# A change to a kernel

A Trainium2 kernel in raw Bass for eight cores. Each change is traced through the code before it is run; then its result is given, and at the end why.

## The inputs

From the reference program:

~~~python
D_MODEL = 2048
BATCH = 4
SEQ = 2048
DEPTH = 1
DEC_BATCH = 128
DEC_SEQ = 4
N_META = 16
CONV_W = 4
D_LRU = D_MODEL
LRU_HEADS = 16
LRU_HEAD_DIM = D_LRU // LRU_HEADS
LRU_C = 8.0
D_SSD = D_MODEL
SSD_HEAD_DIM = 64
SSD_HEADS = D_SSD // SSD_HEAD_DIM
SSD_GROUPS = 4
SSD_STATE = 128
SSD_CHUNK = 128
D_BC = SSD_GROUPS * SSD_STATE
D_CONV_SSD = D_SSD + 2 * D_BC
D_MIX = D_LRU + D_SSD
D_IN_PROJ = 2 * D_LRU + D_SSD + D_CONV_SSD + SSD_HEADS
D_FF = 4 * D_MODEL
EPS = 1e-6
def setup_inputs(seed: int = 0) -> dict:
    key = jax.random.key(seed)
    ks = jax.random.split(key, 32)
    f32 = jnp.float32
    def nrm(k, shape, scale):
        return jax.random.normal(k, shape, f32) * scale
    a0 = jax.random.uniform(ks[10], (DEPTH, D_LRU), f32, 0.9, 0.999)
    s = a0 ** (1.0 / LRU_C)
    lru_lambda = jnp.log(s) - jnp.log1p(-s)
    dt0 = jnp.exp(jax.random.uniform(ks[14], (DEPTH, SSD_HEADS), f32, np.log(1e-3), np.log(1e-1)))
    dt_bias = dt0 + jnp.log(-jnp.expm1(-dt0))
    return {
        "x_prompt": nrm(ks[0], (BATCH, SEQ, D_MODEL), 1.0),
        "x_sample": nrm(ks[1], (DEC_BATCH, DEC_SEQ, D_MODEL), 1.0),
        "state_lru_h": nrm(ks[2], (DEPTH, DEC_BATCH, D_LRU), 0.5),
        "state_lru_conv": nrm(ks[3], (DEPTH, DEC_BATCH, CONV_W - 1, D_LRU), 1.0),
        "state_ssd": nrm(ks[4], (DEPTH, DEC_BATCH, SSD_HEADS, SSD_HEAD_DIM, SSD_STATE), 0.1),
        "state_ssd_conv": nrm(ks[5], (DEPTH, DEC_BATCH, CONV_W - 1, D_CONV_SSD), 1.0),
        "meta_tokens": nrm(ks[6], (N_META, D_MODEL), 1.0),
        "g_mix": 1.0 + nrm(ks[7], (DEPTH, D_MODEL), 0.02),
        "w_in": nrm(ks[8], (DEPTH, D_MODEL, D_IN_PROJ), D_MODEL ** -0.5),
        "conv_lru_w": nrm(ks[9], (DEPTH, CONV_W, D_LRU), CONV_W ** -0.5),
        "conv_lru_b": nrm(ks[11], (DEPTH, D_LRU), 0.02),
        "lru_wa": nrm(ks[12], (DEPTH, LRU_HEADS, LRU_HEAD_DIM, LRU_HEAD_DIM), LRU_HEAD_DIM ** -0.5),
        "lru_ba": nrm(ks[13], (DEPTH, LRU_HEADS, LRU_HEAD_DIM), 0.02),
        "lru_wx": nrm(ks[15], (DEPTH, LRU_HEADS, LRU_HEAD_DIM, LRU_HEAD_DIM), LRU_HEAD_DIM ** -0.5),
        "lru_bx": nrm(ks[16], (DEPTH, LRU_HEADS, LRU_HEAD_DIM), 0.02),
        "lru_lambda": lru_lambda,
        "g_lru_out": 1.0 + nrm(ks[17], (DEPTH, D_LRU), 0.02),
        "conv_ssd_w": nrm(ks[18], (DEPTH, CONV_W, D_CONV_SSD), CONV_W ** -0.5),
        "conv_ssd_b": nrm(ks[19], (DEPTH, D_CONV_SSD), 0.02),
        "dt_bias": dt_bias,
        "a_log": jnp.log(jax.random.uniform(ks[20], (DEPTH, SSD_HEADS), f32, 1.0, 16.0)),
        "d_skip": 1.0 + nrm(ks[21], (DEPTH, SSD_HEADS), 0.1),
        "g_ssd_out": 1.0 + nrm(ks[22], (DEPTH, D_SSD), 0.02),
        "w_out": nrm(ks[23], (DEPTH, D_MIX, D_MODEL), D_MIX ** -0.5),
        "g_mlp": 1.0 + nrm(ks[24], (DEPTH, D_MODEL), 0.02),
        "w_up": nrm(ks[25], (DEPTH, D_MODEL, D_FF), D_MODEL ** -0.5),
        "w_down": nrm(ks[26], (DEPTH, D_FF, D_MODEL), D_FF ** -0.5),
        "g_final": 1.0 + nrm(ks[27], (D_MODEL,), 0.02),
    }
~~~

## The kernel

This version passes the check below. Parts that the changes do not touch are left out, as marked.

~~~python
import numpy as np
import concourse.bass as bass
import concourse.mybir as mybir
from concourse.bass_utils import run_bass_kernel_spmd
from contextlib import ExitStack
F32 = mybir.dt.float32
BF16 = mybir.dt.bfloat16
AF = mybir.ActivationFunctionType
ALU = mybir.AluOpType
MUL, ADD, SUB = ALU.mult, ALU.add, ALU.subtract
D = 2048
NPRE = 1040
# ... lines 13 to 16 left out
C_CSW, C_CSB, C_GSSD, C_DSK, C_DTB, C_ALOG, C_FLAG, C_GFIN, NCOLS = 176, 272, 296, 312, 328, 329, 330, 336, 352
PW, TW = 347, 364
PT = [(0, PW), (PW, PW), (2 * PW, NPRE - 2 * PW)]
MT = [(0, TW), (TW, TW), (2 * TW, TW)]
TT = [(0, TW), (TW, TW), (2 * TW, NU - 2 * TW)]
# ... lines 22 to 27 left out
def round_list(part):
    if part == 0:
        return [(k, 0, t) for k in "PM" for t in ("B", 0, 1)] + [("DP", 0, 0), ("DM", 0, 0)] + \
               [(k, 0, t) for t in (2, 3) for k in "PM"] + [("M", 0, "C")]
    z = [("Z", part - 1, j) for j in range(4)]
    if part < 4:
        return z + [(k, part, t) for t in ("B", 0, 1, 2, 3) for k in "PM"] + [("M", part, "C")]
# ... lines 35 to 37 left out
ROUNDS = [round_list(p) for p in range(6)]
JOBS = [[(key, ti) for key in r for ti in range(3)] for r in ROUNDS]
ORDER = [key for r in ROUNDS for key in r]
HEAD0 = 12
def slab_key(key):
    kind, g, t = key
    return ("x" if kind in "PM" else kind, g, t)
SLAB_ORDER, LAST_USE, CONV_AFTER, CONV_NO, P_NO, M_NO = [], {}, {}, {}, {}, {}
for _i, _key in enumerate(ORDER):
# ... lines 47 to 51 left out
    if _key[0] == "P":
        P_NO[_key] = len(P_NO)
    if _key[0] == "M":
        M_NO[_key] = len(M_NO)
# ... lines 56 to 64 stand in the diff
PRE_N = [None] + [[12 + (11 * c) // 3 for c in range(9)]] * 3 + [[12 + 9 * (c // 2) + 4 * (c % 2) for c in range(9)]]
POST_N = [None] + [[n + 2 for n in PRE_N[1]]] * 3 + [[n + 2 for n in PRE_N[4]]]
SEG_N = [None] + [[9] + [n + 1 for n in PRE_N[p][:-1]] for p in range(1, 5)]
EXP_N = [None] + [[n + (1 - n) % 3 for n in SEG_N[p]] for p in range(1, 5)]
# ... lines 69 to 77 left out
def w_tile(k):
    kind, g, t = SLAB_ORDER[k]
# ... lines 80 to 86 left out
    return {"B": 64 + g, "C": 68 + g}.get(t, 48 + 4 * g + (t if t in (0, 1, 2, 3) else 0))
def ssd_channel(g, t):
    return {"B": 16 + g, "C": 20 + g}.get(t, 4 * g + (t if t in (0, 1, 2, 3) else 0))
# ... lines 90 to 92 left out
    def ev(self, *name):
        self.n += self.step
        self.at[name] = self.n
        return self.handle, self.step
class Waits:
    def __init__(self, engine):
        self.engine, self.seen = engine, {}
    def wait_ge(self, sem, *name):
        if self.engine is None or sem is None:
            return
        value = sem.at[name]
        if self.seen.get(sem, 0) < value:
            self.seen[sem] = value
            self.engine.wait_ge(sem.handle, value)
# ... lines 107 to 120 left out
def build():
    nc = bass.Bass("TRN2", target_bir_lowering=False)
    def din(name, shape, dt=F32):
        return nc.dram_tensor(name, list(shape), dt, kind="ExternalInput").ap()
    def dout(name, shape, dt=F32):
        return nc.dram_tensor(name, list(shape), dt, kind="ExternalOutput").ap()
# ... lines 127 to 153 left out
    with ExitStack() as st:
        NAR = 106400
        arena_t = st.enter_context(nc.sbuf_tensor("arena", [128, NAR], BF16))
# ... lines 157 to 164 left out
        PE, AC, DV, PO = sem("pe_done"), sem("act_done"), sem("dve_done"), sem("pool_done")
# ... lines 166 to 185 left out
        def stage(pe, act, dve, pool, sp):
# ... lines 187 to 194 left out
            with nc.Block() as block:
                @block.tensor
                def _(e):
                    pe(e, Waits(e))
                @block.scalar
                def _(e):
                    act(e, Waits(e))
                @block.vector
                def _(e):
                    dve(e, Waits(e))
                @block.gpsimd
                def _(e):
                    pool(e, Waits(e))
                @block.sync
                def _(e):
                    sp(e, Waits(e))
        class Arena:
            def __init__(self):
                self.off = 0
            def alloc(self, shape, dt):
                n = int(np.prod(shape[1:]))
                nb = n * (2 if dt == F32 else 1)
                off = (self.off + 31) // 32 * 32
                assert off + nb <= NAR, ("arena overflow", off, nb)
                v = arena_t[:, off:off + nb]
                if dt == F32:
                    v = v.bitcast(F32)
                if shape[0] < 128:
                    v = v[0:shape[0]]
                if len(shape) == 3:
                    v = v.rearrange("p (a b) -> p a b", a=shape[1])
                elif len(shape) == 4:
                    v = v.rearrange("p (a b c) -> p a b c", a=shape[1], b=shape[2])
                self.off = off + nb
                return v
            def alloc2(self, shape, dt):
                return [self.alloc(shape, dt) for _ in range(2)]
        A = Arena()
        cols = A.alloc([128, NCOLS], F32)
# ... lines 234 to 249 left out
        PH_BASE = A.off
# ... lines 251 to 258 left out
        def const_pool(e, w):
# ... lines 260 to 262 left out
            for name, t_, n in (("idb", ident_b, 128), ("idf", ident_f, 32)):
                e.memset(t_, 1.0).then_inc(*PO.ev(name, 0))
                w.wait_ge(PO, name, 0)
                e.affine_select(out=t_, in_=t_, pattern=[[-1, n]], compare_op=ALU.is_equal, fill=0.0, base=0,
                                channel_multiplier=1).then_inc(*PO.ev(name, 1))
            e.memset(mask, 1.0).then_inc(*PO.ev("mk", 0))
            w.wait_ge(PO, "mk", 0)
            e.affine_select(out=mask, in_=mask, pattern=[[1, 128]], compare_op=ALU.is_ge, fill=0.0, base=0,
                            channel_multiplier=-1).then_inc(*PO.ev("mk", 1))
            e.memset(mask_s, 1.0).then_inc(*PO.ev("ms", 0))
            w.wait_ge(PO, "ms", 0)
            e.affine_select(out=ms3, in_=ms3, pattern=[[4, 16], [1, 4]], compare_op=ALU.is_ge, fill=0.0, base=0,
                            channel_multiplier=-1).then_inc(*PO.ev("ms", 1))
            w.wait_ge(PO, "ms", 1)
            e.affine_select(out=ms3, in_=ms3, pattern=[[-4, 16], [0, 4]], compare_op=ALU.is_ge, fill=0.0, base=0,
                            channel_multiplier=1).then_inc(*PO.ev("ms", 2))
            e.memset(seqmask, 1.0).then_inc(*PO.ev("sq", 0))
            w.wait_ge(PO, "sq", 0)
            e.affine_select(out=seqmask, in_=seqmask, pattern=[[-4, 16]], compare_op=ALU.is_ge, fill=0.0, base=0,
                            channel_multiplier=1).then_inc(*PO.ev("sq", 1))
            w.wait_ge(PO, "sq", 1)
            e.affine_select(out=seqmask, in_=seqmask, pattern=[[4, 16]], compare_op=ALU.is_ge, fill=0.0, base=3,
                            channel_multiplier=-1).then_inc(*PO.ev("sq", 2))
        def const_act(e, w):
            w.wait_ge(C_IN, "cols")
            e.activation(out=cneg, in_=cols[:, C_LAM:C_LAM + 16], func=AF.Exp, scale=-1.0).then_inc(*AC.ev("cn0"))
            e.activation(out=acol, in_=cols[0:32, C_ALOG:C_ALOG + 1], func=AF.Exp).then_inc(*AC.ev("ac0"))
            w.wait_ge(AC, "cn0")
            e.activation(out=cneg, in_=cneg, func=AF.Ln, bias=1.0, scale=1.0).then_inc(*AC.ev("cn1"))
# ... lines 292 to 301 left out
        A.off = PH_BASE
        wsl = [A.alloc([128, 16, 128], BF16) for _ in range(NSLAB)]
        YB = A.off
        ybuf = A.alloc([128, 16, NU], F32)
        MISC = A.off
        A.off = YB
        xnP = A.alloc([128, 16, NPRE], BF16)
        xnM = A.alloc([128, 16, NM], BF16)
        urP = A.alloc2([128, 1044], BF16)
# ... lines 311 to 316 left out
        MISC_END = A.off
        tailst = A.alloc2([128, 67], F32)
        LB = A.off
        xsP = A.alloc([128, 4, 3 * PW], BF16)
        BsP = A.alloc([128, 3 * PW], BF16)
# ... lines 322 to 327 stand in the diff
        xlm = A.alloc([128, NM], BF16)
        ram, iim, mm = (A.alloc([128, NM], F32) for _ in range(3))
        gl = A.alloc2([128, NU], BF16)
        gw = [A.alloc([128, 2, 128], BF16) for _ in range(3)]
        LRU_SMALL = A.off
        hsfin = A.alloc([128, 16, 16], F32)
# ... lines 334 to 340 stand in the diff
        rs = A.alloc2([128, TW], F32)
        dtw = A.alloc([128, 16, 32], BF16)
        A.off = XB
        dtT, dA, acum = (A.alloc([32, NPRE + NU], F32) for _ in range(3))
# ... lines 345 to 347 left out
        A.off = XB
# ... lines 349 to 358 left out
        uo = [A.alloc([128, 4, 128], BF16) for _ in range(NUO)]
# ... lines 360 to 364 left out
        CH_END = A.off
# ... lines 366 to 370 left out
        SAMPLES_END = A.off
        A.off = XB
        stb = [A.alloc([128, 16, 128], F32) for _ in range(3)]
        stT = [A.alloc([128, 2048], BF16) for _ in range(3)]
# ... lines 375 to 378 left out
        assert A.off <= CH_END, (A.off, CH_END)
        A.off = XB
        uS = A.alloc([128, 16, NU], BF16)
        US_END = A.off
        A.off = LB
        uL = A.alloc([128, 16, NU], BF16)
        assert A.off <= LRU_SMALL
        A.off = US_END
        assert US_END <= XB + 3 * 4096 + 3 * 2048
        usq_s = A.alloc([128, 16, 64], BF16)
        rstd_s = A.alloc([128, 4, 64], F32)
        S6 = A.off
        A.off = MISC
# ... lines 392 to 394 left out
        sqf = [A.alloc([128, HNU], F32) for _ in range(NSQ)]
        assert A.off <= MISC_END
        hpT, hbuf = uS, uL
        A.off = S6
        wsl += [A.alloc([128, 16, 128], BF16) for _ in range(NSLAB)]
# ... lines 400 to 402 left out
        sqb = [t[:, 0:HNU].bitcast(BF16) for t in yt6]
        def evac_engine(key):
            return DV if key[0] == "P" and key[1] < 4 else AC
        def bank3(b0, width):
# ... lines 407 to 412 stand in the diff
                return BsP if t == "B" else xsP[:, t, :]
            return Bs[g % 2] if t == "B" else Cs[g % 2] if t == "C" else xs[g % 2][:, t, :]
        def samples_of(u):
            return u[:, 1028:1140].rearrange("p (s j) -> p s j", j=7)
# ... lines 417 to 433 left out
        def pe_job(e, w, key, ti):
            kind = key[0]
            xn, tiles, shift = (xnP, PT, 0) if kind in ("P", "DP") else (xnM, MT, 0) if kind == "M" else (uS, TT, 0) if kind == "O" else (xnM, TT, 4)
# ... lines 437 to 449 left out
            else:
                w.wait_ge(DV, "xn", ti if xn is xnP else 3 + min(2, ti + (1 if shift else 0)))
            ps.wait_free(w, ti)
            ps.hold(ti, evac_engine(key), "ev", *key, 0 if ti < 2 else 1)
            for kc in range(16):
                i = e.matmul(out, lhsT=wt[:, kc, :], rhs=xn[:, kc, c0:c0 + n], start=kc == 0, stop=kc == 15)
            i.then_inc(*PE.ev("L", *key, ti))
        def pe_conv(e, w, key):
            kind, g, t = key
            d = dg[CONV_NO[key] % 2]
            w.wait_ge(PO, "dg", *key)
            w.wait_ge(evac_engine(key), "ev", *key, 1)
            for ti in range(3):
                ps.wait_free(w, 3 + ti)
                ps.hold(3 + ti, AC, "cv", *key)
                bk = ps_all[:, 3 + ti, :]
                if kind == "P":
                    c0, n = PT[ti]
                    u = urP[P_NO[key] % 2]
# ... lines 469 to 474 left out
                if kind == "M" and ti == 2:
                    w.wait_ge(PO, "ux", *key)
                    for k in range(4):
                        i = e.matmul(by_seq(bk[:, n:n + 64]), lhsT=d[:, k, :], rhs=samples_of(u)[:, :, k:k + 4], start=k == 0, stop=k == 3)
            i.then_inc(*PE.ev("cv", *key))
        def pe_gate(e, w, kind, h, which):
            tiles, xl = (PT, xlp) if kind == "P" else (TT, xlm)
            w.wait_ge(GW_IN[h % 3], "gw", h)
            w.wait_ge(AC, "cv", kind, 4, h)
            for ti, (c0, n) in enumerate(tiles):
# ... lines 485 to 488 left out
        def pe_dt_turns(e, w, step):
            if step == 0:
                w.wait_ge(DV, "wM")
                for b in (6, 7):
                    ps.wait_free(w, b)
                    ps.hold(b, DV, "tokm", b - 6)
                    for cc in range(4):
                        c0 = NPRE + 128 * (4 * (b - 6) + cc)
                        for x, src in enumerate((dtT, dA, acum)):
# ... lines 498 to 504 left out
            for c, (c0, q) in enumerate(PCH):
# ... lines 506 to 509 left out
        def pe_first_b(e, w, g):
            for b, cs in ((3, (1, 2, 3, 4)), (4, (5, 6, 7, 8)), (5, (0,))):
                ps.wait_free(w, b)
                ps.hold(b, AC, "bt9", g, b)
                w.wait_ge(AC, "cv", "P", g, "B")
# ... lines 515 to 518 left out
        def pe_first_x(e, w, g, c):
# ... lines 520 to 523 left out
            w.wait_ge(AC, "cv", "P", g, 3)
# ... lines 525 to 527 left out
        def pe_first_state(e, w, g, c):
# ... lines 529 to 535 left out
            e.matmul(ps_all[:, 5, :], lhsT=Bt9[0:q, c, :], rhs=xw[c % 2][0:q, :], start=c == 0, stop=c == 8).then_inc(*PE.ev("sup", g, c))
# ... lines 537 to 548 left out
        def pe_chunk_pre(e, w, g, c, before):
# ... lines 550 to 555 left out
            if c == 0:
                w.wait_ge(AC, "cv", "M", g, "C")
# ... lines 558 to 587 left out
        def pe_decode(e, w, m):
# ... lines 589 to 592 left out
            if x == 0:
                w.wait_ge(SX_IN[q % 3], "stT", q)
                w.wait_ge(PO, "st", 3)
                for ch in range(16):
                    i = e.matmul(ps_all[:, b, 4 * ch:4 * ch + 4], lhsT=stT[q % 3][:, 128 * ch:128 * ch + 128], rhs=Cs_s[:, ch // 4, 4 * q:4 * q + 4], start=True, stop=True)
            else:
                w.wait_ge(DV, "Bm", q)
                for j in range(4):
                    ch = 4 * (x - 1) + j
                    i = e.matmul(ps_all[:, b, 128 * j:128 * j + 128], lhsT=xw_s[:, 128 * ch:128 * ch + 128], rhs=Bm[q % 2][:, 128 * (x - 1):128 * x], start=True, stop=True)
            i.then_inc(*PE.ev("dec", m))
        def pe_samples_ssq(e, w):
# ... lines 605 to 607 left out
            for ch in range(16):
                i = e.matmul(ps_all[:, 6, 64 * (ch // 4):64 * (ch // 4) + 64], lhsT=ones_b, rhs=usq_s[:, ch, :], start=ch % 4 == 0, stop=ch % 4 == 3)
            i.then_inc(*PE.ev("ussq_s"))
        def pe_lru_ssq(e, w, h):
            w.wait_ge(AC, "sqb", h)
            for ti, (t0, nt) in enumerate(TT):
# ... lines 614 to 618 left out
        def mix_pe(e, w):
            for t in range(3):
                pe_sums(e, w, t, range(16))
            for p in range(6):
                for n, (key, ti) in enumerate(JOBS[p]):
                    pe_job(e, w, key, ti)
# ... lines 625 to 631 stand in the diff
                            pe_gate(e, w, "M", 15, n - 1)
                        if n - 2 in LSQ_N:
                            pe_lru_ssq(e, w, LSQ_N[n - 2])
                    if p in (0, 5):
# ... lines 636 to 639 left out
                    if n in POST_N[p]:
                        pe_chunk_post(e, w, p - 1, POST_N[p].index(n), SSQ_N[p].get(n - 2))
                    if n in PRE_N[p]:
                        pe_chunk_pre(e, w, p - 1, PRE_N[p].index(n), SSQ_N[p].get(n))
# ... lines 644 to 647 left out
                    if p == 4 and n >= HEAD0:
# ... lines 649 to 651 left out
                        if i == 3:
                            pe_conv(e, w, ("P", 4, h))
                        if i in (4, 5):
                            pe_gate(e, w, "P", h, i - 4)
# ... lines 656 to 668 left out
        def act_rstd(e, w, t):
# ... lines 670 to 672 left out
            if t >= 2:
                w.wait_ge(DV, "xn", t - 2)
            e.activation(out=r, in_=ps_all[:, 6 + t % 2, 0:n], func=AF.Ln, bias=epsc[:, 0:1], scale=1.0 / D).then_inc(*AC.ev("ln", t))
            w.wait_ge(AC, "ln", t)
            e.activation(out=r, in_=r, func=AF.Exp, scale=-0.5).then_inc(*AC.ev("rs", t))
        def act_evac(e, w, key, piece):
            kind, g, t = key
            w.wait_ge(PE, "L", *key, 1 + piece)
            if kind == "M":
                u, m = urM[M_NO[key] % 2], M_NO[key]
                if m >= 2:
                    w.wait_ge(PE, "cv", *M_ORDER[m - 2])
                if piece == 0:
                    i = e.copy(out=u[:, 0:2 * TW].rearrange("p (b t) -> p b t", b=2), in_=ps_all[:, 0:2, 0:TW])
                else:
                    e.copy(out=u[:, 2 * TW:1028], in_=ps_all[:, 2, 0:300])
                    e.copy(out=samples_of(u)[:, :, 3:7], in_=by_seq(ps_all[:, 2, 300:364]))
                    if m >= 2:
                        w.wait_ge(TL_OUT[m % 2], "tail", m - 2)
# ... lines 692 to 698 stand in the diff
                    i = e.copy(out=u[:, 3 + 2 * PW:3 + NPRE], in_=ps_all[:, 2, 0:NPRE - 2 * PW])
            elif kind == "O":
                if piece == 0:
                    i = e.copy(out=ybuf[:, t, 0:2 * TW].rearrange("p (b t) -> p b t", b=2), in_=ps_all[:, 0:2, 0:TW])
                else:
                    i = e.copy(out=ybuf[:, t, 2 * TW:NU], in_=ps_all[:, 2, 0:NU - 2 * TW])
            elif kind in "ZG":
                if kind == "Z":
                    dst, func = zs[:, t, :], AF.Silu
                    if g:
                        w.wait_ge(DV, "ya", g - 1, 8)
                        w.wait_ge(PO, "st", g - 1)
# ... lines 711 to 718 left out
            else:
                wd, c0, n = (PW, 0, NPRE) if kind == "DP" else (TW, NPRE, NU)
                w.wait_ge(DV, "xn", 5)
                bias = cols[0:32, C_DTB:C_DTB + 1]
                if piece == 0:
                    i = e.activation(out=dtT[:, c0:c0 + 2 * wd].rearrange("p (b t) -> p b t", b=2), in_=ps_all[0:32, 0:2, 0:wd], func=AF.Exp, bias=bias, scale=1.0)
# ... lines 725 to 730 stand in the diff
            wd = PW if kind == "P" else TW
            if g == 4:
                if kind == "P":
                    dst = xlp
                    if t:
                        w.wait_ge(DV, "q", "P", t - 1)
# ... lines 737 to 740 left out
                e.activation(out=thirds(dst, wd), in_=bank3(3, wd), func=AF.Identity, bias=cols[:, C_CLB + t:C_CLB + t + 1], scale=1.0).then_inc(*AC.ev("cv", *key))
                return
            ch = ssd_channel(g, t)
            if kind == "P" and g:
                w.wait_ge(PE, "sup", g - 1, 8)
            if kind == "M" and g >= 2:
                w.wait_ge(DV, "ya", g - 2, 8)
                w.wait_ge(PO, "st", g - 2)
            e.activation(out=thirds(dst_of(key), wd), in_=bank3(3, wd), func=AF.Silu, bias=cols[:, C_CSB + ch:C_CSB + ch + 1], scale=1.0).then_inc(*AC.ev("cv", *key))
        def act_dt_log(e, w):
            for k in ("DP", "DM"):
                w.wait_ge(AC, "ev", k, 0, 0, 1)
            e.activation(out=dtT, in_=dtT, func=AF.Ln, bias=1.0, scale=1.0).then_inc(*AC.ev("dtl"))
        def act_dt_decay(e, w):
            w.wait_ge(DV, "dbias")
            for c, (c0, q) in enumerate(PCH):
                i = e.activation(out=dA[:, c0:c0 + q], in_=acum[:, c0:c0 + q], func=AF.Exp, bias=dbias[:, c:c + 1], scale=-1.0)
            i.then_inc(*AC.ev("wP"))
            for c in range(8):
                c0 = NPRE + 128 * c
                i = e.activation(out=dA[:, c0:c0 + 128], in_=acum[:, c0:c0 + 128], func=AF.Exp, bias=acum[:, c0 + 127:c0 + 128], scale=-1.0)
            i.then_inc(*AC.ev("wM"))
            e.activation(out=decs, in_=acum[:, NPRE:NPRE + 1024].rearrange("p (c t) -> p c t", c=8)[:, :, 127], func=AF.Exp).then_inc(*AC.ev("decs"))
            c0 = NPRE + SQ0
# ... lines 765 to 800 left out
        def act_chunk_rstd(e, w, g, c):
            w.wait_ge(AC, "ssq", g, c)
            e.activation(out=ssq, in_=ssq, func=AF.Ln, bias=epsc[:, 0:1], scale=1.0 / 512).then_inc(*AC.ev("uln", g, c))
            w.wait_ge(AC, "uln", g, c)
            e.activation(out=ssq, in_=ssq, func=AF.Exp, scale=-0.5).then_inc(*AC.ev("urs", g, c))
# ... lines 806 to 808 left out
        def act_samples_rstd(e, w):
            w.wait_ge(PE, "ussq_s")
            e.activation(out=rstd_s, in_=ps_all[:, 6, 0:256].rearrange("p (g t) -> p g t", g=4), func=AF.Ln, bias=epsc[:, 0:1], scale=1.0 / 512).then_inc(*AC.ev("rs_s", 0))
            w.wait_ge(AC, "rs_s", 0)
            e.activation(out=rstd_s, in_=rstd_s, func=AF.Exp, scale=-0.5).then_inc(*AC.ev("rs_s", 1))
# ... lines 814 to 818 left out
        def act_lru_rstd(e, w):
            w.wait_ge(PE, "lssq", 15)
            e.activation(out=rstdL[:, 0:2 * TW].rearrange("p (b t) -> p b t", b=2), in_=ps_all[:, 3:5, 0:TW], func=AF.Ln, bias=epsc[:, 0:1], scale=1.0 / D)
            e.activation(out=rstdL[:, 2 * TW:NU], in_=ps_all[:, 5, 0:NU - 2 * TW], func=AF.Ln, bias=epsc[:, 0:1], scale=1.0 / D).then_inc(*AC.ev("lnL"))
            w.wait_ge(AC, "lnL")
            e.activation(out=rstdL, in_=rstdL, func=AF.Exp, scale=-0.5).then_inc(*AC.ev("rsL"))
# ... lines 825 to 845 left out
        def act_gate(e, w, kind, h, which):
            n, wd = (NPRE, PW) if kind == "P" else (NU, TW)
            dst = ((rap, iip) if kind == "P" else (ram, iim))[which]
            bias = (hba, hbx)[which][:, h:h + 1]
# ... lines 850 to 852 left out
            e.activation(out=thirds(dst, wd), in_=bank3(3, wd), func=AF.Tanh, bias=bias, scale=0.5).then_inc(*AC.ev("gate", kind, h, which))
        def act_decay(e, w, kind, h):
            r = rap[:, 0:NPRE] if kind == "P" else ram[:, 0:NU]
            w.wait_ge(AC, "gate", kind, h, 0)
            e.activation(out=r, in_=r, func=AF.Exp, bias=hc[:, h:h + 1], scale=hc[:, h:h + 1]).then_inc(*AC.ev("a", kind, h))
        def act_root(e, w, kind, h):
            m = mp[:, 0:NPRE] if kind == "P" else mm[:, 0:NU]
            w.wait_ge(DV, "aa", kind, h)
            e.activation(out=m, in_=m, func=AF.Sqrt, bias=1.0, scale=-1.0).then_inc(*AC.ev("root", kind, h))
        def mix_act(e, w):
# ... lines 863 to 866 left out
            for p in range(6):
                for n, (key, ti) in enumerate(JOBS[p]):
                    if evac_engine(key) is AC and ti:
# ... lines 870 to 882 left out
                        if n in LSQ_N:
                            act_lru_square(e, w, LSQ_N[n])
                        continue
                    if n in RSTD_N[p]:
# ... lines 887 to 893 stand in the diff
                            act_dt_log(e, w)
                        if key == ("M", 0, 3) and ti == 2:
                            act_dt_decay(e, w)
                        continue
                    act_first(e, w, p - 1, n)
                    if n in POST_N[p]:
                        act_chunk_post(e, w, p - 1, POST_N[p].index(n))
                    if n - 1 in POST_N[p][:8]:
                        act_chunk_square(e, w, p - 1, POST_N[p].index(n - 1))
                    if n in PRE_N[p]:
                        act_chunk_pre(e, w, p - 1, PRE_N[p].index(n), SSQ_N[p].get(n))
                    if p == 4 and n == LAST_SSQ_N:
                        act_chunk_ssq(e, w, 3, 7)
                    if p == 4 and n >= HEAD0:
# ... lines 908 to 910 left out
                        if i == 3:
                            act_conv(e, w, ("P", 4, h))
                        if i in (4, 5):
                            act_gate(e, w, "P", h, i - 4)
                        if i == 5:
                            if h:
                                act_decay(e, w, "M", h - 1)
                            act_decay(e, w, "P", h)
                        if i == 8:
# ... lines 920 to 922 left out
                            act_root(e, w, "P", h)
# ... lines 924 to 928 left out
        def dve_xn(e, w, t, kcs):
            c0, n = XT[t]
            dst = xnP if t < 3 else xnM
            for kc in kcs:
                w.wait_ge(AC, "rs", t)
                i = e.scalar_tensor_tensor(out=dst[:, kc, c0:c0 + n], in0=xst[t % 3][:, kc, 0:n], scalar=cols[:, C_GMIX + kc:C_GMIX + kc + 1], in1=rs[t % 2][:, 0:n], op0=MUL, op1=MUL)
                if kc == 15:
                    i.then_inc(*DV.ev("xn", t))
        def dve_evac(e, w, key, piece):
# ... lines 938 to 944 stand in the diff
                i = e.tensor_copy(out=u[:, 3 + 2 * PW:3 + NPRE], in_=ps_all[:, 2, 0:NPRE - 2 * PW])
            i.then_inc(*DV.ev("ev", *key, piece))
        def dve_dt(e, w):
            w.wait_ge(AC, "dtl")
            e.tensor_scalar(out=dA, in0=dtT, scalar1=acol[:, 0:1], scalar2=None, op0=MUL).then_inc(*DV.ev("dA"))
            w.wait_ge(DV, "dA")
            for c0, q in PCH + [(NPRE + 128 * c, 128) for c in range(8)]:
                i = e.tensor_tensor_scan(out=acum[:, c0:c0 + q], data0=ones_f[0:32, 0:q], data1=dA[:, c0:c0 + q], initial=0.0, op0=MUL, op1=ADD)
            c0 = NPRE + SQ0
            a3, d3 = by_seq(acum[:, c0:c0 + 64]), by_seq(dA[:, c0:c0 + 64])
            e.tensor_copy(out=a3[:, :, 0], in_=d3[:, :, 0]).then_inc(*DV.ev("sc", 0))
            for t in range(1, 4):
                w.wait_ge(DV, "sc", t - 1)
                e.tensor_tensor(out=a3[:, :, t], in0=a3[:, :, t - 1], in1=d3[:, :, t], op=ADD).then_inc(*DV.ev("sc", t))
            w.wait_ge(DV, "sc", 3)
            e.tensor_tensor(out=d3, in0=a3[:, :, 3:4].to_broadcast([32, 16, 4]), in1=a3, op=SUB).then_inc(*DV.ev("sd"))
            e.tensor_copy(out=dbias[:, 8:9], in_=acum[:, NPRE - 1:NPRE]).then_inc(*DV.ev("db", 8))
            for c in range(7, -1, -1):
# ... lines 963 to 965 left out
                if c:
                    i = e.tensor_tensor(out=dbias[:, c:c + 1], in0=dbias[:, c + 1:c + 2], in1=last, op=ADD)
                else:
                    i = e.scalar_tensor_tensor(out=dbias[:, 0:1], in0=dbias[:, 1:2], scalar=cols[0:32, C_FLAG:C_FLAG + 1], in1=last, op0=MUL, op1=ADD)
                i.then_inc(*(DV.ev("db", c) if c else DV.ev("dbias")))
        def dve_dt_weights(e, w):
            w.wait_ge(AC, "wP")
            e.tensor_tensor(out=dA[:, 0:16], in0=dA[:, 0:16], in1=dtT[:, 0:16], op=MUL)
            e.scalar_tensor_tensor(out=dA[:, 16:NPRE], in0=dA[:, 16:NPRE], scalar=cols[0:32, C_FLAG:C_FLAG + 1], in1=dtT[:, 16:NPRE], op0=MUL, op1=MUL).then_inc(*DV.ev("wP"))
            w.wait_ge(AC, "wM")
            e.tensor_tensor(out=dA[:, NPRE:NPRE + SQ0], in0=dA[:, NPRE:NPRE + SQ0], in1=dtT[:, NPRE:NPRE + SQ0], op=MUL).then_inc(*DV.ev("wM"))
            w.wait_ge(AC, "wS")
            e.tensor_tensor(out=dA[:, NPRE + SQ0:], in0=dA[:, NPRE + SQ0:], in1=dtT[:, NPRE + SQ0:], op=MUL).then_inc(*DV.ev("wS"))
# ... lines 979 to 990 left out
        def dve_first_x(e, w, g, c):
# ... lines 992 to 994 left out
            if c >= 2:
                w.wait_ge(PE, "sup", g, c - 2)
# ... lines 997 to 1004 left out
        def dve_first(e, w, g, n):
            for c in {4: (0, 1), 5: (2, 3), 6: (4, 5), 7: (6, 7), 8: (8,)}.get(n, ()):
                dve_first_x(e, w, g, c)
            if n == 9:
                w.wait_ge(PE, "sup", g, 8)
# ... lines 1010 to 1056 left out
        def dve_chunk_post(e, w, g, c):
# ... lines 1058 to 1060 left out
            if c < 8:
                w.wait_ge(PE, "su", g, c)
                w.wait_ge(DV, "hd", g, c)
                e.tensor_tensor(out=hT, in0=hT, in1=ps_all[:, 7, :], op=ADD).then_inc(*DV.ev("h", g, c))
# ... lines 1065 to 1098 left out
        def dve_decode(e, w, m):
# ... lines 1100 to 1113 left out
            for j in range(4):
                ch = 4 * (x - 1) + j
# ... lines 1116 to 1124 left out
        def dve_samples(e, w):
# ... lines 1126 to 1128 left out
            e.tensor_tensor(out=yo, in0=yo, in1=ysum, op=ADD).then_inc(*DV.ev("ys", 1))
            w.wait_ge(DV, "ys", 1)
            w.wait_ge(PO, "st", 3)
# ... lines 1132 to 1135 left out
        def dve_q(e, w, kind, h):
            x, r, i_, m = lru(kind)
            w.wait_ge(AC, "gate", kind, h, 1)
            e.scalar_tensor_tensor(out=i_, in0=i_, scalar=1.0, in1=x, op0=ADD, op1=MUL).then_inc(*DV.ev("q", kind, h))
# ... lines 1140 to 1153 left out
        def dve_scan(e, w, kind, h):
            x, r, i_, m = lru(kind)
            w.wait_ge(DV, "bt", kind, h)
            if kind == "P":
                e.tensor_tensor_scan(out=m, data0=r, data1=m, initial=0.0, op0=MUL, op1=ADD).then_inc(*DV.ev("scan", "P", h))
                w.wait_ge(DV, "scan", "P", h)
                e.tensor_tensor(out=tmpc[:, h:h + 1], in0=m[:, NPRE - 1:NPRE], in1=m[:, 15:16], op=SUB).then_inc(*DV.ev("hd", h))
                w.wait_ge(DV, "hd", h)
                e.scalar_tensor_tensor(out=h0col[:, h:h + 1], in0=tmpc[:, h:h + 1], scalar=fcol, in1=m[:, 15:16], op0=MUL, op1=ADD).then_inc(*DV.ev("hs", "P", h))
# ... lines 1163 to 1169 left out
            e.tensor_tensor(out=m0, in0=m0, in1=tmp16, op=ADD).then_inc(*DV.ev("s1", h))
            e.memset(r0, 0.0).then_inc(*DV.ev("s2", h))
            w.wait_ge(DV, "s2", h)
            w.wait_ge(DV, "hs", "P", h)
            e.tensor_tensor_scan(out=m, data0=r, data1=m, initial=h0col[:, h:h + 1], op0=MUL, op1=ADD).then_inc(*DV.ev("scan", "M", h))
# ... lines 1175 to 1181 left out
        def mix_dve(e, w):
            for t in range(2):
                e.memset(urP[t][:, 0:3], 0.0)
            for t in range(3):
                dve_xn(e, w, t, range(16))
            for p in range(5):
                for n, (key, ti) in enumerate(JOBS[p]):
                    if evac_engine(key) is DV and ti:
# ... lines 1190 to 1203 left out
                    if n in POST_N[p]:
                        dve_chunk_post(e, w, p - 1, POST_N[p].index(n))
                    if n in PRE_N[p]:
                        dve_chunk_pre(e, w, p - 1, PRE_N[p].index(n))
                    if n in RSTD_N[p]:
                        dve_chunk_norm(e, w, *RSTD_N[p][n])
                    if n in SEG_N[p]:
                        dve_seg(e, w, p - 1, SEG_N[p].index(n))
                    if p == 4 and n >= HEAD0:
# ... lines 1213 to 1224 left out
                        if i == 2 and h:
                            dve_bt(e, w, "P", h - 1)
                        if i == 3 and h:
                            dve_scan(e, w, "P", h - 1)
                            dve_q(e, w, "M", h - 1)
                        if i == 6:
                            dve_q(e, w, "P", h)
                            if h:
                                dve_aa(e, w, "M", h - 1)
                            dve_aa(e, w, "P", h)
# ... lines 1235 to 1237 left out
            dve_bt(e, w, "P", 15)
            dve_scan(e, w, "P", 15)
# ... lines 1240 to 1250 left out
            src = w_out[t, :, 2048:4096] if kind == "O" else w_in[w_tile(k)]
            e.dma_start(out=wsl[k % NSLAB], in_=src.rearrange("p (k n) -> p k n", k=16)).then_inc(*W_IN[k % NSLAB].ev("wi", k))
        def pool_diag(e, w, key):
# ... lines 1254 to 1264 stand in the diff
            if m >= 2:
                w.wait_ge(PE, "cv", *M_ORDER[m - 2])
            if g == 4:
                w.wait_ge(LC_IN, "lc")
                src = lcT[:, t, :]
            else:
                w.wait_ge(SC_IN, "sc")
                src = scT[:, ssd_channel(g, t), :]
            e.tensor_copy(out=samples_of(urM[m % 2])[:, :, 0:3], in_=src.rearrange("p (s j) -> p s j", j=3)).then_inc(*PO.ev("ux", *key))
        def pool_stash(e, w, g):
            w.wait_ge(AC, "ev", "Z", g, 3, 1)
            w.wait_ge(AC, "cv", "M", g, "C")
            e.tensor_copy(out=zs_s[:, 4 * g:4 * g + 4, :], in_=zs[:, :, SQ0:NU])
            e.tensor_copy(out=Cs_s[:, g, :], in_=Cs[g % 2][:, SQ0:NU]).then_inc(*PO.ev("st", g))
# ... lines 1279 to 1288 left out
        def chunks_done(w):
            w.wait_ge(DV, "ya", 3, 8)
            w.wait_ge(PO, "st", 3)
# ... lines 1292 to 1294 left out
        def mix_pool(e, w):
            e.dma_start(out=dtw, in_=w_dt.rearrange("p (k n) -> p k n", k=16)).then_inc(*DW_IN.ev("dtw"))
            for k in range(NSLAB):
                pool_slab(e, w, k)
# ... lines 1299 to 1311 stand in the diff
                        for h in range(3):
                            pool_gate_w(e, w, h)
                    if 1 <= p <= 4 and n == 12:
                        pool_stash(e, w, p - 1)
                    if p == 4 and n >= HEAD0:
                        h, i = (n - HEAD0) // 9, (n - HEAD0) % 9
                        if i == 0:
                            pool_diag(e, w, ("P", 4, h))
                        if i == 5:
                            pool_diag(e, w, ("M", 4, h))
# ... lines 1322 to 1329 left out
        def sp_x(e, w, t):
# ... lines 1331 to 1333 left out
            if t >= 3:
                w.wait_ge(DV, "xn", t - 3)
            for c in range(4):
                e.dma_start(out=xst[t % 3][:, 4 * c:4 * c + 4, 0:wd], in_=src[:, 4 * c * wd:(4 * c + 4) * wd].rearrange("p (k t) -> p k t", k=4)).then_inc(*X_IN[(t % 3) * 4 + c].ev("x", t, c))
        def sp_tail(e, w, key):
# ... lines 1339 to 1341 left out
            e.dma_start(out=o_tail[t if g == 4 else 16 + ssd_channel(g, t)], in_=tailst[m % 2]).then_inc(*TL_OUT[m % 2].ev("tail", m))
        def sp_dt(e, w):
            w.wait_ge(DV, "sd")
            e.dma_start(out=ac_dram, in_=acum[:, NPRE:NPRE + NU]).then_inc(*AC_OUT.ev("ac"))
# ... lines 1346 to 1380 left out
        def mix_sp(e, w):
            for t in range(6):
                sp_x(e, w, t)
            for p in range(5):
                for n, (key, ti) in enumerate(JOBS[p]):
# ... lines 1386 to 1399 left out
                    if n in EXP_N[p] and EXP_N[p].index(n) < 8:
                        sp_rb(e, w, p - 1, EXP_N[p].index(n) + 1)
# ... lines 1402 to 1528 left out
        def s6_act(e, w):
# ... lines 1530 to 1538 left out
            for f in range(16):
                w.wait_ge(DV, "ya", f)
                e.activation(out=hpT[:, f, :], in_=ybuf[:, f, :], func=AF.Identity, scale=cols[:, C_GMLP + f:C_GMLP + f + 1]).then_inc(*AC.ev("hp", f))
# ... lines 1542 to 1552 left out
            for f in range(16):
# ... lines 1554 to 1558 left out
                e.activation(out=ybuf[:, f, :], in_=ybuf[:, f, :], func=AF.Identity, scale=cols[:, C_GFIN + f:C_GFIN + f + 1]).then_inc(*AC.ev("yg", f))
# ... lines 1560 to 1564 left out
            e.activation(out=rl[0], in_=rl[0], func=AF.Exp, scale=-0.5).then_inc(*AC.ev("frstd"))
        def s6_dve(e, w):
            def add_squares(f, src, half, whole):
                if f == 0:
                    return
                for x in range(2):
# ... lines 1571 to 1577 left out
                    e.tensor_tensor(out=a, in0=a, in1=sqf[n % NSQ], op=ADD).then_inc(*DV.ev(half, f, x))
                DV.at[whole, f] = DV.at[half, f, 1]
            for f in range(16):
                w.wait_ge(Y_IN[f % 3], "xr", f)
                w.wait_ge(AC, "ev", "O", 5, f, 1)
                e.tensor_tensor(out=ybuf[:, f, :], in0=ybuf[:, f, :], in1=xrb[f % 3], op=ADD).then_inc(*DV.ev("xa", f))
# ... lines 1584 to 1591 left out
                e.tensor_tensor(out=ybuf[:, f, :], in0=ybuf[:, f, :], in1=yt6[f % 2], op=ADD).then_inc(*DV.ev("ya", f))
# ... lines 1593 to 1595 left out
            for c in range(4):
                for j in range(16):
# ... lines 1598 to 1600 left out
                    if c == 0 and j in (2, 3, 4):
                        t0, nt = TT[j - 2]
                        w.wait_ge(PE, "ms", j - 2)
                        e.tensor_scalar(out=rstd2[:, t0:t0 + nt], in0=ps_all[:, 6 + (j - 2) % 2, 0:nt], scalar1=1.0 / D, scalar2=EPS, op0=MUL, op1=ADD).then_inc(*DV.ev("ms", j - 2))
# ... lines 1605 to 1608 left out
                for f in range(16):
# ... lines 1610 to 1620 left out
                    e.tensor_tensor(out=ybuf[:, f, :], in0=ybuf[:, f, :], in1=yt6[n % 2], op=ADD).then_inc(*DV.ev("y", c, f))
# ... lines 1622 to 1677 left out
    cols = np.zeros((128, NCOLS), np.float32)
# ... lines 1679 to 1712 left out
        m.update(xp=by_tile(np.concatenate([xp, np.zeros((1, D), np.float32)], axis=0), PW), xm=by_tile(xm, TW),
                 cols=cc, xr=f(xm[4:].T).reshape(16, 128, NU), st_ssd=st, st_ssd_t=f(st.transpose(0, 2, 1)),
                 st_lru_h=by_chan(f(state_lru_h[0, 16 * c:16 * c + 16]), 16),
                 st_lru_conv=by_chan(f(state_lru_conv[0, 16 * c:16 * c + 16]), 16),
                 st_ssd_conv=by_chan(f(state_ssd_conv[0, 16 * c:16 * c + 16]), 24))
# ... lines 1718 to 1751 left out
~~~

## The check

Each version is built for the chip and then run in the instruction-level simulator with its race detector on. The run must end, and the outputs must be finite and agree with the reference within bounds. A version can fail by a data race, a semaphore race, a deadlock, NaN or inf, wrong values, a read of memory that it has not written, or a refusal by the build. The simulator fills memory that was never written with NaN and refuses most reads of bytes that still belong to an earlier tile. The race detector takes semaphore waits and drains, with what follows from them, as order. Queue order serves between TensorE's matmuls and transposes, except in the row-tile case below; on another engine it does not order a compute instruction's write after an earlier compute instruction's read, whatever the distance. It also counts as data races, when nothing orders them, two engines on one PSUM bank and 32-partition quadrant, reads included; two matmuls from different row tiles of one tiling mode into one bank and quadrant; and two Pool instructions in which different Q7 cores both read or both write the same 16 partitions, the cores being counted from each operand's start partition. A wait on an engine's compute instruction covers its earlier compute instructions. Most reads of SBUF or PSUM bytes last written under another tensor's name are refused, padding included.

## Change 1, to the kernel above

~~~diff
--- before.py
+++ after.py
@@ -56,9 +56,11 @@
     if _key[0] in "PM" and _key[1] < 4:
         CONV_AFTER[ORDER[_i + 1]] = _key
 CONVS = [CONV_AFTER[k] for k in ORDER if k in CONV_AFTER] + [(k, 4, h) for h in range(16) for k in "PM"]
-CONV_NO = {k: i for i, k in enumerate(CONVS)}
 P_ORDER, M_ORDER = list(P_NO), list(M_NO)
 SLAB_NO = {k: i for i, k in enumerate(SLAB_ORDER)}
+POOL_CONVS = [k for k in CONVS if k[0] == "P" and 1 <= k[1] < 4]
+PE_CONVS = [k for k in CONVS if k not in POOL_CONVS]
+CONV_NO = {k: i for i, k in enumerate(PE_CONVS)}
 LOAD_AFTER = {}
 for _k in range(NSLAB, len(SLAB_ORDER)):
     LOAD_AFTER.setdefault(LAST_USE[SLAB_ORDER[_k - NSLAB]], []).append(_k)
@@ -322,6 +324,8 @@
         Bt9 = A.alloc([128, 9, 128], BF16)
         xs, Bs, Cs = [A.alloc([128, 4, NM], BF16)], [A.alloc([128, NM], BF16)], [A.alloc([128, NM], BF16)]
         LB_END = A.off
+        pcv = [A.alloc([128, NPRE], F32) for _ in range(3)]
+        PCV_END = A.off
         A.off = LB
         xlp = A.alloc([128, 3 * PW], BF16)
         rap, iip, mp = (A.alloc([128, 3 * PW], F32) for _ in range(3))
@@ -334,7 +338,7 @@
         h0T = A.alloc([128, 16, 16], F32)
         tmp16 = A.alloc([128, 16], F32)
         lcT = A.alloc([128, 16, 48], BF16)
-        XB = max(A.off, LB_END)
+        XB = max(A.off, PCV_END)
         A.off = LB_END
         xst = [A.alloc([128, 16, TW], F32) for _ in range(3)]
         xsq = [A.alloc([128, TW], F32) for _ in range(4)]
@@ -407,6 +411,8 @@
             return ps_all[:, b0:b0 + 3, 0:width]
         def thirds(ap, width):
             return ap[:, 0:3 * width].rearrange("p (b t) -> p b t", b=3)
+        def on_pool(key):
+            return key[0] == "P" and 1 <= key[1] < 4
         def dst_of(key):
             kind, g, t = key
             if kind == "P":
@@ -625,7 +631,7 @@
                     if p == 0:
                         for t, kc in SQ_N.get(n, ()):
                             pe_sums(e, w, t, [kc])
-                    if ti == 2 and key in CONV_AFTER:
+                    if ti == 2 and key in CONV_AFTER and not on_pool(CONV_AFTER[key]):
                         pe_conv(e, w, CONV_AFTER[key])
                     if p == 5:
                         if n in (1, 2):
@@ -692,7 +698,7 @@
                     i = e.copy(out=tailst[m % 2], in_=ps_all[:, 2, 297:364])
             elif kind == "P":
                 u, m = urP[P_NO[key] % 2], P_NO[key]
-                w.wait_ge(PE, "cv", *P_ORDER[m - 2])
+                w.wait_ge(PO if on_pool(P_ORDER[m - 2]) else PE, "cv", *P_ORDER[m - 2])
                 if piece == 0:
                     i = e.copy(out=u[:, 3:3 + 2 * PW].rearrange("p (b t) -> p b t", b=2), in_=ps_all[:, 0:2, 0:PW])
                 else:
@@ -725,6 +731,12 @@
                 else:
                     i = e.activation(out=dtT[:, c0 + 2 * wd:c0 + n], in_=ps_all[0:32, 2, 0:n - 2 * wd], func=AF.Exp, bias=bias, scale=1.0)
             i.then_inc(*AC.ev("ev", *key, piece))
+        def act_pool_conv(e, w, key):
+            kind, g, t = key
+            ch = ssd_channel(g, t)
+            w.wait_ge(PO, "cv", *key)
+            w.wait_ge(PE, "sup", g - 1, 8)
+            e.activation(out=dst_of(key)[:, 0:NPRE], in_=pcv[POOL_CONVS.index(key) % 2][:, 0:NPRE], func=AF.Silu, bias=cols[:, C_CSB + ch:C_CSB + ch + 1], scale=1.0).then_inc(*AC.ev("cv", *key))
         def act_conv(e, w, key):
             kind, g, t = key
             w.wait_ge(PE, "cv", *key)
@@ -887,7 +899,9 @@
                         act_chunk_rstd(e, w, *RSTD_N[p][n])
                     if p and n in EXP_N[p]:
                         act_chunk_exp(e, w, p - 1, EXP_N[p].index(n))
-                    if ti == 2 and key in CONV_AFTER:
+                    if ti == 2 and key in CONV_AFTER and not on_pool(CONV_AFTER[key]):
+                        if p and on_pool(ORDER[ORDER.index(CONV_AFTER[key]) - 1]):
+                            act_pool_conv(e, w, ORDER[ORDER.index(CONV_AFTER[key]) - 1])
                         act_conv(e, w, CONV_AFTER[key])
                     if p == 0:
                         if key == ("DM", 0, 0) and ti == 2:
@@ -938,7 +952,7 @@
             u, m = urP[P_NO[key] % 2], P_NO[key]
             w.wait_ge(PE, "L", *key, 1 + piece)
             if m >= 2:
-                w.wait_ge(PE, "cv", *P_ORDER[m - 2])
+                w.wait_ge(PO if on_pool(P_ORDER[m - 2]) else PE, "cv", *P_ORDER[m - 2])
             if piece == 0:
                 i = e.tensor_copy(out=u[:, 3:3 + 2 * PW].rearrange("p (b t) -> p b t", b=2), in_=ps_all[:, 0:2, 0:PW])
             else:
@@ -1254,11 +1268,27 @@
             kind, g, t = key
             c = CONV_NO[key]
             if c >= 2:
-                w.wait_ge(PE, "cv", *CONVS[c - 2])
+                w.wait_ge(PE, "cv", *PE_CONVS[c - 2])
             for k in range(4):
                 col = C_CLW + 16 * k + t if g == 4 else C_CSW + 24 * k + ssd_channel(g, t)
                 i = e.tensor_scalar(out=dg[c % 2][:, k, :], in0=ident_b, scalar1=cols[:, col:col + 1], scalar2=None, op0=MUL)
             i.then_inc(*PO.ev("dg", *key))
+        def pool_conv(e, w, key):
+            kind, g, t = key
+            c = POOL_CONVS.index(key)
+            u, out = urP[P_NO[key] % 2], pcv[c % 2][:, 0:NPRE]
+            ch = ssd_channel(g, t)
+            w.wait_ge(DV, "xn", 5)
+            w.wait_ge(evac_engine(key), "ev", *key, 1)
+            if c >= 2:
+                w.wait_ge(AC, "cv", *POOL_CONVS[c - 2])
+            tap = lambda k: cols[:, C_CSW + 24 * k + ch:C_CSW + 24 * k + ch + 1]
+            e.tensor_scalar(out=out, in0=u[:, 0:NPRE], scalar1=tap(0), scalar2=None, op0=MUL).then_inc(*PO.ev("tap", 0, *key))
+            for k in range(1, 4):
+                w.wait_ge(PO, "tap", k - 1, *key)
+                e.tensor_scalar(out=pcv[2], in0=u[:, k:k + NPRE], scalar1=tap(k), scalar2=None, op0=MUL).then_inc(*PO.ev("prod", k, *key))
+                w.wait_ge(PO, "prod", k, *key)
+                e.tensor_tensor(out=out, in0=out, in1=pcv[2], op=ADD).then_inc(*(PO.ev("tap", k, *key) if k < 3 else PO.ev("cv", *key)))
         def pool_ext(e, w, key):
             kind, g, t = key
             m = M_NO[key]
@@ -1299,13 +1329,17 @@
             e.dma_start(out=scT, in_=st_sc).then_inc(*SC_IN.ev("sc"))
             for p in range(6):
                 for n, (key, ti) in enumerate(JOBS[p]):
-                    if ti == 0 and key in CONV_AFTER:
+                    if ti == 0 and key in CONV_AFTER and CONV_AFTER[key][1] == 0:
                         pool_diag(e, w, CONV_AFTER[key])
+                    if ti == 0 and (on_pool(key) or key[0] == "M" and 1 <= key[1] < 4 and key[2] == "C"):
+                        pool_diag(e, w, ("M",) + key[1:])
                     if ti == 0 and key[0] == "M":
                         pool_ext(e, w, key)
                     if ti == 2:
                         for k in LOAD_AFTER.get(key, ()):
                             pool_slab(e, w, k)
+                    if ti == 2 and on_pool(key):
+                        pool_conv(e, w, key)
                     if p == 1 and n == 15:
                         w.wait_ge(DV, "xn", 5)
                         e.dma_start(out=lcT, in_=st_lc).then_inc(*LC_IN.ev("lc"))
~~~

### Trace

1. The diff, hunk by hunk.
 - Tables: `POOL_CONVS` holds the P convolutions of groups 1 to 3 (15 keys). `PE_CONVS` holds the rest, and `CONV_NO` now numbers only those.
 - Arena: `pcv`, three `[128, NPRE]` F32 buffers, goes after `LB_END`, ending at `PCV_END`.
 - `XB = max(A.off, PCV_END)`.
 - `on_pool(key)` is added.
 - PE skips `pe_conv` for pool keys.
 - `act_evac` and `dve_evac` wait on PO or PE "cv" for the `urP` slot.
 - `act_pool_conv` is new: Silu from `pcv[c % 2]` into `xsP`/`BsP`, AC "cv".
 - `mix_act` calls it before the `act_conv` of the following M key.
 - `pool_diag` waits on `PE_CONVS[c - 2]`.
 - `pool_conv` is new: four taps on Pool through `pcv[c % 2]` and scratch `pcv[2]`, PO "tap", "prod" and "cv".
 - `mix_pool` moves the diag calls and calls `pool_conv` at ti == 2.

2. Does every PE convolution still get its diagonal? In round 1 the order is Z×4, (P,1,B), (M,1,B), (P,1,0) and so on, ending (M,1,3), (M,1,C). `pool_diag` runs for ("M",1,t) at (P,1,t) ti 0, and for ("M",1,"C") at its own ti 0. ("M",0,"C") comes at the first Z of round 1, where `CONV_AFTER[key][1] == 0`. This is the `PE_CONVS` order, so slots `c % 2` alternate and each reuse waits for PE "cv" of c-2. Heads keep their own calls at i == 0 and i == 5. The numbering agrees on both engines.

3. Does each pool key get its Silu once? At (P,1,0) ti 2, `CONV_AFTER` gives (M,1,B); the key before that in `ORDER` is (P,1,B), which is on pool. At (M,1,C) ti 2 it gives (M,1,3), preceded by (P,1,3). At ("Z",1,0) it gives (M,1,C), preceded by (M,1,3), which is skipped. That makes five per round, each before the next round's `pe_first_b` and `pe_first_x` wait for AC "cv" on P keys. Covered.

4. `urP` reuse: evacuation of P number m waits for "cv" of m-2, by PO if that key is on pool. For (P,4,0), m-2 is (P,3,2), PO; for (P,1,B) it is in group 0, PE. PO "cv" sits on the last add, and a wait on it covers the earlier Pool reads of u. Reads run to `u[:, 3:1043]` of 1044, with columns 0:3 zeroed by DVE at the start of `mix_dve`. Those memsets precede the "ev" that Pool awaits. Closed.

5. Can Pool, ACT and PE wait in a circle? `pool_conv` for (P,1,1), c = 2, waits for AC "cv" of (P,1,B). That is emitted at (P,1,0) ti 2 and needs PO "cv" of (P,1,B), issued earlier on Pool, and PE "sup" (0, 8). DVE waits for that same event at n == 9, while (P,1,B) starts at n = 12. No cycle is seen in the printed lines.

6. Operands: Pool reads bf16 and F32 SBUF with a [P,1] F32 scalar and touches no PSUM. Every tile begins at partition 0, so each core keeps its own partitions. Within `pool_conv` "tap" and "prod" are awaited, so add k-1 has finished before the scratch is rewritten at k. Inside one call the chain is ordered.

7. Where do the `pcv` bytes lie? Sizes are in bf16 elements from the aligned start of `LB`, with every allocation aligned to 32. NM is 1092 (728 + 364) and NU is 1088 (1024 + 64).
 - First layout: xsP 0 to 4164; BsP 4192 to 5233; Bt9 5248 to 6400; xs 6400 to 10768; Bs 10784 to 11876; Cs 11904 to 12996 = `LB_END`. Then `pcv[0]` 13024 to 15104, `pcv[1]` 15104 to 17184, `pcv[2]` 17184 to 19264.
 - Second layout, also from `LB`: xlp to 1041; rap 1056 to 3138; iip 3168 to 5250; mp 5280 to 7362; xlm 7392 to 8484; ram 8512 to 10696; iim 10720 to 12904; mm 12928 to 15112; gl 15136 to 17312; gw 17312 to 18080; hsfin to 18592; h0T to 19104; tmp16 to 19136; lcT 19136 to 19904.
 So `XB` stays at 19904, set by `A.off`, and the arena does not grow. The known assertion `uL` 17408 <= `LRU_SMALL` 18080 agrees with these sums.

8. The old overlap first: `xst` also begins at `LB_END`, and `xst[0]` (11648 elements) holds all of `pcv`. `w.wait_ge(DV, "xn", 5)` in `pool_conv` covers its DVE readers, and through "rs" the ACT squares and the loads. Closed for `xst`.

9. Is the second layout idle while `pcv` is in use? `pcv[2]` covers all three `gw` tiles, `hsfin`, `h0T`, `tmp16` and the first 128 elements of `lcT`. In `mix_pool`, `if p == 1 and n == 15:` issues `e.dma_start(out=lcT, in_=st_lc)` and, in the same block, `pool_gate_w` for heads 0 to 2. The body of `pool_gate_w` is left out; the `lcT` load is printed in full.

10. Round 1 by trip: Z takes n 0 to 11, (P,1,B) n 12 to 14, (M,1,B) 15 to 17, (P,1,0) 18 to 20. Pool runs `pool_conv` (P,1,B) at n = 14. Its last instruction, `e.tensor_tensor(out=out, in0=out, in1=pcv[2], op=ADD)`, reads `pcv[2]` and raises PO "cv". At n = 15 Pool waits only for DV "xn" 5, which it has already seen, and issues the `lcT` DMA into 19136 to 19904. No wait on that add stands between them, so a DMA write is unordered with a Pool read of 19136 to 19264.

11. The other side: at n = 20 `pool_conv` (P,1,0) writes `out=pcv[2]`, all 2080 elements. Its waits are DV "xn" 5, DV "ev", and PO "tap"/"prod"; c = 1 skips the AC wait. None is on LC_IN, whose printed wait is in `pool_ext` for `g == 4`, in round 4. Could a semaphore carry that order indirectly? DV "ev" of (P,1,0) follows PE's "L" and does not depend on `lcT`. The Trainium skill's DMA page says that only the full completion semaphore shows that data has landed, so DMA and Pool writes are unordered on the same bytes.

12. Even with lucky timing, fourteen later convolutions overwrite the first 128 elements of `lcT`, in heads 0 to 2, and `gw` too where it is loaded then. Heads in round 4 would use tap products as conv history. That is a second, later fault.

13. Forecast: the diagonals, the Silu order and the `urP` slots hold. The scratch `pcv[2]` shares bytes with `lcT`, loaded by DMA in round 1, and no wait orders the two in either direction. The unordered pair is present on every schedule and is met in round 1, ahead of the wrong values in round 4, so a data race is expected first.

Verdict before the run: it fails with a data race (chance of passing: 4 in 100).

### Result

The version failed with a data race.

~~~text
RaceCondition: Single-core race (core 0)
WRITE(arena) without proper synchronization with prior op READ(arena) which is Pool instruction #97, but this WRITE is only synchronized with Pool instructions through #96. The current op is SDMA packets on SWDGE queue 0 (qPoolDynamic) engines 0,1,2,3,4,5,6,7,8,9,10,11,12,13,14,15 (#15 on engine 0).
Prior Instruction I-22633 :  PL TensorTensor out=[dt.float32@arena_set+32400:[[53200, 128], [1, 1040]]] in=[dt.float32@arena_set+32400:[[53200, 128], [1, 1040]], dt.float32@arena_set+34480:[[53200, 128], [1, 1040]]] op=AluOpType.add  update:S[pool_done]++1
Current Instruction I-22635 :  PL DMACopy out=[dt.bfloat16@arena_set+70912:[[106400, 128], [1, 768]]] in=[dt.float32@st_lru_conv_set:[[768, 128], [1, 768]]] queue=qPoolDynamic mode=Copy oob_is_err=True cce_op=AluOpType.bypass single_packet=False ant_dge_precooked=False  update:S[lru_conv_loaded]+=16
~~~

## Trying a fix

Step 10 found it: Pool #97 (I-22633) is the last add of (P,1,B), reading `pcv[2]` at float32 34480, bf16 68960 to 71040. I-22635 loads `lcT` at 70912, synchronized only through #96. The scratch must leave every table loaded in round 1, `gw` included.

~~~diff
--- before.py
+++ after.py
@@ -325,5 +325,5 @@
         xs, Bs, Cs = [A.alloc([128, 4, NM], BF16)], [A.alloc([128, NM], BF16)], [A.alloc([128, NM], BF16)]
         LB_END = A.off
-        pcv = [A.alloc([128, NPRE], F32) for _ in range(3)]
+        pcv = [A.alloc([128, NPRE], F32) for _ in range(2)]
         PCV_END = A.off
         A.off = LB
@@ -737,5 +737,5 @@
             w.wait_ge(PO, "cv", *key)
             w.wait_ge(PE, "sup", g - 1, 8)
-            e.activation(out=dst_of(key)[:, 0:NPRE], in_=pcv[POOL_CONVS.index(key) % 2][:, 0:NPRE], func=AF.Silu, bias=cols[:, C_CSB + ch:C_CSB + ch + 1], scale=1.0).then_inc(*AC.ev("cv", *key))
+            e.activation(out=dst_of(key)[:, 0:NPRE], in_=pcv[0], func=AF.Silu, bias=cols[:, C_CSB + ch:C_CSB + ch + 1], scale=1.0).then_inc(*AC.ev("cv", *key))
         def act_conv(e, w, key):
             kind, g, t = key
@@ -1277,17 +1277,17 @@
             kind, g, t = key
             c = POOL_CONVS.index(key)
-            u, out = urP[P_NO[key] % 2], pcv[c % 2][:, 0:NPRE]
+            u, out = urP[P_NO[key] % 2], pcv[0]
             ch = ssd_channel(g, t)
             w.wait_ge(DV, "xn", 5)
             w.wait_ge(evac_engine(key), "ev", *key, 1)
-            if c >= 2:
-                w.wait_ge(AC, "cv", *POOL_CONVS[c - 2])
+            if c >= 1:
+                w.wait_ge(AC, "cv", *POOL_CONVS[c - 1])
             tap = lambda k: cols[:, C_CSW + 24 * k + ch:C_CSW + 24 * k + ch + 1]
             e.tensor_scalar(out=out, in0=u[:, 0:NPRE], scalar1=tap(0), scalar2=None, op0=MUL).then_inc(*PO.ev("tap", 0, *key))
             for k in range(1, 4):
                 w.wait_ge(PO, "tap", k - 1, *key)
-                e.tensor_scalar(out=pcv[2], in0=u[:, k:k + NPRE], scalar1=tap(k), scalar2=None, op0=MUL).then_inc(*PO.ev("prod", k, *key))
+                e.tensor_scalar(out=pcv[1], in0=u[:, k:k + NPRE], scalar1=tap(k), scalar2=None, op0=MUL).then_inc(*PO.ev("prod", k, *key))
                 w.wait_ge(PO, "prod", k, *key)
-                e.tensor_tensor(out=out, in0=out, in1=pcv[2], op=ADD).then_inc(*(PO.ev("tap", k, *key) if k < 3 else PO.ev("cv", *key)))
+                e.tensor_tensor(out=out, in0=out, in1=pcv[1], op=ADD).then_inc(*(PO.ev("tap", k, *key) if k < 3 else PO.ev("cv", *key)))
         def pool_ext(e, w, key):
             kind, g, t = key
~~~

Two buffers end at `LB` + 17184, below `gw` at 17312, and `XB` stays put. The single output is rewritten only after AC "cv" of the previous pool key, which ACT issues at the same trip and which needs only an earlier PO "cv", so no circle appears. The bytes still overlap `mm` and `gl`, likely first written in round 4 behind ACT's Silus. Left-out lines and hidden numerical or instruction faults remain the risk. Chance of passing: 80 in 100.

The patched version passed the check.

The run confirms the patch, which was not run on a chip. It cures the fault: the scratch leaves `lcT`, and the later write of step 11 goes with it. Alternating outputs are given up. "at the same trip" fails for (P,2,B) and (P,3,B), whose predecessor's Silu ACT issues 15 trips earlier, in the round before; "needs only" omits PE "sup". For `gw` the calls of `pool_gate_w` are printed, but not its body.

## Why change 1 failed

Bytes reused by a rewound arena need an order, as a wait, a chain of waits or an explicit drain gives it, from the old tile's last use to the new tile's first write. The rule is the checker's: waits give order, and Pool queue order does not put a write after an earlier read by a Pool compute instruction. Before the change the `lcT` load shared bytes only with `xst`, which the "xn" 5 wait covered. By the printed code a chip would be harmed too: fourteen later convolutions rewrite the shared `lcT` bytes before round 4 reads them (not run).

The trace in hindsight. The forecast was right. Steps 7 and 10 decided it.

Step 10 is false where it says "Pool waits only for DV "xn" 5": at n = 15 `pool_ext` of ("M", 1, "B") also names PE "cv" of ("M", 0, 3) and SC_IN "sc". Both were met earlier (a wait in `pool_slab` at n = 2 covers the first, `pool_ext` in round 0 waited for the second), so the finding stands.

Step 8 rested on left-out lines, the squares and the waits for the loads, and the `gw` part of steps 9 and 12 on `pool_gate_w`, also left out. The later overwriting of `lcT` and `gw` cannot occur in the patched version, whose buffers end at 17184; it was not run separately. The message settles only the `lcT` load after the read (step 10); the later write of step 11 was not reported.

To carry over. When a change adds a buffer to an arena that is rewound and laid out again, compute its byte range against every later layout. For each overlapped tile, find the waits that put its first write after the buffer's last use, or the buffer's first write after the tile's last use. A load ordered between two uses of the buffer is still overwritten by the later one.
